# Dense feed-forward weight stream: each half now carries four rows of k with gate and up columns side by side, loaded by two DMAs and consumed by full-bank matmuls

A Trainium2 kernel in raw Bass, reviewed for correctness before it was run.

## The reference

~~~python
import math
import jax, jax.numpy as jnp
from jax import lax
import numpy as np
D_MODEL = 1024
BATCH = 1
SEQ = 256
DEPTH = 2
N_HEADS = 8
HEAD_DIM = 64
V_HEAD_DIM = 2 * HEAD_DIM
ATTN_QK_W = N_HEADS * 2 * HEAD_DIM
ATTN_V_W = N_HEADS * V_HEAD_DIM
Q_BLOCK = 128
CONV_W = 1024
CONV_K = 3
NUM_BUCKETS = 32
MAX_DISTANCE = 128
FF_DENSE = 2816
N_EXPERTS = 8
TOP_K = 2
FF_EXPERT = 3584
RMS_EPS = 1e-6
IN_W = 2 * ATTN_QK_W + ATTN_V_W + 3 * CONV_W + 2 * D_MODEL
N_DENSE_LAYERS = (DEPTH + 1) // 2
N_MOE_LAYERS = DEPTH // 2
kernel_name = "hybrid_diffattn_shortconv_moe_trunk"
def lambda_init_fn(layer_idx):
    return 0.8 - 0.6 * math.exp(-0.3 * layer_idx)
def rmsnorm(x, g):
    xf = x.astype(jnp.float32)
    y = xf * lax.rsqrt(jnp.mean(xf * xf, axis=-1, keepdims=True) + RMS_EPS)
    return (y * g.astype(jnp.float32)).astype(x.dtype)
def t5_causal_bucket(dist):
    max_exact = NUM_BUCKETS // 2
    is_small = dist < max_exact
    d = jnp.maximum(dist, 1).astype(jnp.float32)
    large = max_exact + (jnp.log(d / max_exact) / math.log(MAX_DISTANCE / max_exact)
                         * (NUM_BUCKETS - max_exact)).astype(jnp.int32)
    large = jnp.minimum(large, NUM_BUCKETS - 1)
    return jnp.where(is_small, dist, large)
def diff_attention(q, k, v, bias_dist, lam, lam_init, subln_g):
    B, S = q.shape[0], q.shape[1]
    nblk = S // Q_BLOCK
    scale = HEAD_DIM ** -0.5
    qb = q.reshape(B, nblk, Q_BLOCK, N_HEADS, 2, HEAD_DIM).swapaxes(0, 1)
    kf = k.astype(jnp.float32)
    vf = v.astype(jnp.float32)
    kpos = jnp.arange(S, dtype=jnp.int32)
    g = subln_g.astype(jnp.float32) * (1.0 - lam_init)
    def one_block(args):
        blk, qblk = args
        qpos = blk * Q_BLOCK + jnp.arange(Q_BLOCK, dtype=jnp.int32)
        dist = qpos[:, None] - kpos[None, :]
        bias = bias_dist[:, jnp.maximum(dist, 0)]
        s = jnp.einsum('bqhmd,bkhmd->bhmqk', qblk.astype(jnp.float32) * scale, kf)
        s = s + bias[None, :, None]
        s = jnp.where(dist >= 0, s, -jnp.inf)
        p = jax.nn.softmax(s, axis=-1)
        w = p[:, :, 0] - lam * p[:, :, 1]
        o = jnp.einsum('bhqk,bkhe->bqhe', w, vf)
        o = o * lax.rsqrt(jnp.mean(o * o, axis=-1, keepdims=True) + RMS_EPS) * g
        return o
    out = lax.map(one_block, (jnp.arange(nblk, dtype=jnp.int32), qb))
    return out.swapaxes(0, 1).reshape(B, S, ATTN_V_W).astype(q.dtype)
def short_gated_conv(h, gate_b, gate_c, conv_w):
    u = gate_c * h
    up = jnp.pad(u, ((0, 0), (CONV_K - 1, 0), (0, 0)))
    S = h.shape[1]
    y = conv_w[0] * up[:, 0:S] + conv_w[1] * up[:, 1:S + 1] + conv_w[2] * up[:, 2:S + 2]
    return gate_b * y
def swiglu(h, w_gu, w_down):
    gu = h @ w_gu
    g, u = jnp.split(gu, 2, axis=-1)
    return (jax.nn.silu(g) * u) @ w_down
def moe_swiglu(h, router_w, w_gu, w_down):
    B, S, D = h.shape
    xf = h.reshape(B * S, D)
    logits = (xf @ router_w).astype(jnp.float32)
    top_v, top_i = lax.top_k(logits, TOP_K)
    gates = jax.nn.softmax(top_v, axis=-1)
    cw = jnp.sum(jax.nn.one_hot(top_i, N_EXPERTS, dtype=jnp.float32) * gates[..., None], axis=1)
    cw = cw.astype(h.dtype)
    out = jnp.zeros_like(xf)
    for e in range(N_EXPERTS):
        out = out + cw[:, e:e + 1] * swiglu(xf, w_gu[e], w_down[e])
    return out.reshape(B, S, D)
def setup_inputs(seed: int = 0) -> dict:
    key = jax.random.key(seed)
    ks = jax.random.split(key, 17)
    f32 = jnp.float32
    nrm = lambda k, shape, s: (jax.random.normal(k, shape, f32) * s)
    x = jax.random.normal(ks[0], (BATCH, SEQ, D_MODEL), f32)
    rel_bias = nrm(ks[1], (NUM_BUCKETS, N_HEADS), 0.5)
    mix_norm_g = 1.0 + nrm(ks[2], (DEPTH, D_MODEL), 0.02)
    w_in = nrm(ks[3], (DEPTH, D_MODEL, IN_W), D_MODEL ** -0.5)
    lam_qk = nrm(ks[4], (DEPTH, 4, HEAD_DIM), 0.1)
    subln_g = 1.0 + nrm(ks[5], (DEPTH, V_HEAD_DIM), 0.02)
    conv_w = nrm(ks[6], (DEPTH, CONV_K, CONV_W), CONV_K ** -0.5)
    w_o_attn = nrm(ks[7], (DEPTH, ATTN_V_W, D_MODEL), ATTN_V_W ** -0.5)
    w_o_conv = nrm(ks[8], (DEPTH, CONV_W, D_MODEL), CONV_W ** -0.5)
    w_o = nrm(ks[9], (DEPTH, D_MODEL, D_MODEL), D_MODEL ** -0.5)
    ffn_norm_g = 1.0 + nrm(ks[10], (DEPTH, D_MODEL), 0.02)
    dense_w_gate_up = nrm(ks[11], (N_DENSE_LAYERS, D_MODEL, 2 * FF_DENSE), D_MODEL ** -0.5)
    dense_w_down = nrm(ks[12], (N_DENSE_LAYERS, FF_DENSE, D_MODEL), FF_DENSE ** -0.5)
    router_w = nrm(ks[13], (N_MOE_LAYERS, D_MODEL, N_EXPERTS), D_MODEL ** -0.5)
    expert_w_gate_up = nrm(ks[14], (N_MOE_LAYERS, N_EXPERTS, D_MODEL, 2 * FF_EXPERT), D_MODEL ** -0.5)
    expert_w_down = nrm(ks[15], (N_MOE_LAYERS, N_EXPERTS, FF_EXPERT, D_MODEL), FF_EXPERT ** -0.5)
    final_norm_g = 1.0 + nrm(ks[16], (D_MODEL,), 0.02)
    return {"x": x, "rel_bias": rel_bias, "mix_norm_g": mix_norm_g, "w_in": w_in,
            "lam_qk": lam_qk, "subln_g": subln_g, "conv_w": conv_w,
            "w_o_attn": w_o_attn, "w_o_conv": w_o_conv, "w_o": w_o,
            "ffn_norm_g": ffn_norm_g, "dense_w_gate_up": dense_w_gate_up,
            "dense_w_down": dense_w_down, "router_w": router_w,
            "expert_w_gate_up": expert_w_gate_up, "expert_w_down": expert_w_down,
            "final_norm_g": final_norm_g}
def reference(x, rel_bias, mix_norm_g, w_in, lam_qk, subln_g, conv_w, w_o_attn, w_o_conv, w_o,
              ffn_norm_g, dense_w_gate_up, dense_w_down, router_w, expert_w_gate_up,
              expert_w_down, final_norm_g):
    B, S, D = x.shape
    dists = jnp.arange(S, dtype=jnp.int32)
    bias_dist = rel_bias.astype(jnp.float32)[t5_causal_bucket(dists)].T
    offs = np.cumsum([ATTN_QK_W, ATTN_QK_W, ATTN_V_W, CONV_W, CONV_W, CONV_W, D_MODEL]).tolist()
    for l in range(DEPTH):
        h = rmsnorm(x, mix_norm_g[l])
        z = h @ w_in[l]
        q, k, v, ch, cb, cc, ga, gc = jnp.split(z, offs, axis=-1)
        q = q.reshape(B, S, N_HEADS, 2, HEAD_DIM)
        k = k.reshape(B, S, N_HEADS, 2, HEAD_DIM)
        v = v.reshape(B, S, N_HEADS, V_HEAD_DIM)
        lq = lam_qk[l].astype(jnp.float32)
        lam_init = lambda_init_fn(l)
        lam = jnp.exp(jnp.sum(lq[0] * lq[1])) - jnp.exp(jnp.sum(lq[2] * lq[3])) + lam_init
        a = diff_attention(q, k, v, bias_dist, lam, lam_init, subln_g[l])
        c = short_gated_conv(ch, cb, cc, conv_w[l])
        merged = jax.nn.sigmoid(ga) * (a @ w_o_attn[l]) + jax.nn.sigmoid(gc) * (c @ w_o_conv[l])
        x = x + merged @ w_o[l]
        h = rmsnorm(x, ffn_norm_g[l])
        if l % 2 == 0:
            f = swiglu(h, dense_w_gate_up[l // 2], dense_w_down[l // 2])
        else:
            f = moe_swiglu(h, router_w[l // 2], expert_w_gate_up[l // 2], expert_w_down[l // 2])
        x = x + f
    return rmsnorm(x, final_norm_g)
_drawn_inputs = setup_inputs
def setup_inputs(seed=0):
    import zlib
    import numpy as np
    out = dict(_drawn_inputs(seed))
    spreads = {}
    factors = {}
    for name, (base, spread) in spreads.items():
        noise = np.random.default_rng([zlib.crc32(name.encode()), seed]).standard_normal(out[name].shape)
        drawn = base * np.exp(spread * noise) if base else spread * noise
        out[name] = __import__('jax').numpy.asarray(drawn.astype(out[name].dtype))
    for name, factor in factors.items():
        out[name] = (out[name] * factor).astype(out[name].dtype)
    return out
~~~

## The kernel before

This version passed the check below.

Parts that the change does not touch are left out, as marked.

~~~python
import math
from contextlib import ExitStack
import concourse.bass as bass
from concourse import mybir
P = 128
F32 = mybir.dt.float32
F32R = mybir.dt.float32r
I32 = mybir.dt.int32
ALU = mybir.AluOpType
ACT = mybir.ActivationFunctionType
AX = mybir.AxisListType.X
D = 1024
SEQ = 256
TT = SEQ // P
KC = D // P
HEADS = 8
HD = 64
NBUCKETS = 32
EPS = 1e-6
DEPTH = 2
FF = 2816
FE = 3584
EXPERTS = 8
CHUNK = 512
HALF = 2048
RAW = 6
SPLIT = 3
FFW = 256
FSTEPS = FF // FFW
MSTEPS = FE // CHUNK
SLOTS = 3
COLS = EXPERTS + SLOTS + 1
LINE = 384
BIG = 1e30
MIX_HALVES = 44
DENSE_HALVES = 3 * FSTEPS
BLOCK_HALVES = 6 * MSTEPS
CYCLES = BLOCK_HALVES // RAW
# ... lines 39 to 41 left out
UNIT = [("q", 0), ("k", 0), ("v", 0), ("q", 1), ("k", 1), ("v", 1), ("ch", 0), ("cc", 0), ("cb", 0),
        ("ch", 1), ("cc", 1), ("cb", 1), ("ga", 0), ("ga", 1), ("gc", 0), ("gc", 1),
        ("conv", 0), ("conv", 1), ("attn", 0), ("attn", 1), ("wo", 0), ("wo", 1)]
UNITS = len(UNIT)
W_IN_COL = {"q": 0, "k": D, "v": 2 * D, "ch": 3 * D, "cb": 4 * D, "cc": 5 * D, "ga": 6 * D, "gc": 7 * D}
S_CONV, S_ATTN, S_WO = (2 * UNIT.index((kind, 0)) for kind in ("conv", "attn", "wo"))
# ... lines 48 to 66 left out
JOBS = mixer_jobs()
JOB_BANKS = {"scores": (4, 5), "turn_w": (6,), "values": (7,), "turn_a": (6,),
             "turn_qk": (4, 5), "turn_u": (4, 5), "turn_b": (4, 5), "turn_m": (6, 7)}
TURNS_OF_ROWS = ("turn_qk", "turn_u", "turn_b")
# ... lines 71 to 80 left out
BANK_AT, JOB_BEFORE, BANK_USES, LAST_JOB = count_bank_uses()
ROW_UNITS = [("q", 0), ("k", 0), ("q", 1), ("k", 1), ("cb", 0), ("cb", 1)]
ACT_ROWS = {(layer, u): 2 * (6 * layer + i + 1) for layer in range(DEPTH) for i, u in enumerate(ROW_UNITS)}
NORM_AT = {0: 0, 1: MIX_HALVES, 2: MIX0[1], 3: MOE0}
NORM_BANK = {0: 0, 1: 4, 2: 0, 3: 4}
X_ADDS = {1: 4, 2: 8, 3: 12}
def lambda_init(layer):
    return 0.8 - 0.6 * math.exp(-0.3 * layer)
def build(nc, x, rel_bias, mix_norm_g, w_in, lam_qk, subln_g, conv_w, w_o_attn, w_o_conv, w_o,
          ffn_norm_g, dense_gu, dense_down, router_w, expert_gu, expert_down, final_norm_g,
          bucket_of, out):
    lines = nc.dram_tensor("bias_lines", (HEADS, P, LINE), F32, kind="Internal").ap()
    with ExitStack() as ctx:
        def sb(name, shape, dt=F32):
            return ctx.enter_context(nc.sbuf_tensor(name, shape, dt))
        def sem(name):
            return ctx.enter_context(nc.semaphore(name))
# ... lines 98 to 100 left out
        X = sb("X", [P, TT, D])
# ... lines 102 to 139 left out
        head_nwi = sb("head_nwi", [P, 2], I32)
        rtr = sb("rtr", [P, KC * EXPERTS])
        rtr_parts = sb("rtr_parts", [P, KC, 2, EXPERTS], F32R)
        logits = sb("logits", [P, TT, EXPERTS])
        beats = sb("beats", [P, TT, EXPERTS, EXPERTS])
        ties = sb("ties", [P, TT, EXPERTS, EXPERTS])
        earlier = sb("earlier", [P, EXPERTS, EXPERTS])
        rank = sb("rank", [P, TT, EXPERTS])
        chosen = sb("chosen", [P, 2, TT, EXPERTS])
# ... lines 149 to 168 left out
        bank = [ctx.enter_context(nc.psum_tensor(f"bank{b}", [P, CHUNK], F32)) for b in range(8)]
# ... lines 170 to 184 left out
        bucket = prob[0:NBUCKETS + 1, 0, :]
        lam_flat = k_buf[:, 0:DEPTH * 4 * HD]
        lamq = lam_flat.rearrange("p (l i d) -> p l i d", l=DEPTH, i=4)
        ffT_hi, ffT_lo = cT_hi[:, 0:CHUNK], cT_lo[:, 0:CHUNK]
        y_hi, y_lo = cT_hi[:, CHUNK:CHUNK + D], cT_lo[:, CHUNK:CHUNK + D]
        pick_r = cT_hi[:, 1536:1792].rearrange("p (t j) -> p t j", t=TT)
        spread_r = cT_hi[:, 1792:2048].rearrange("p (t j) -> p t j", t=TT)
        pick = prob[:, 0, 0:256].rearrange("p (t j) -> p t j", t=TT)
        xg_hi, xg_lo = hT_hi[:, 0:D], hT_lo[:, 0:D]
        hr_hi, hr_lo = tok_d(aT_hi), tok_d(aT_lo)
        x_in = [sem(f"x_in{t}") for t in range(TT)]
        relb_in, bucket_in, lam_in, sub_in, conv_in, rtr_in, gain_in = (
            sem(n) for n in ("relb_in", "bucket_in", "lam_in", "sub_in", "conv_in", "rtr_in", "gain_in"))
        line_out, bias_in, out_sent = sem("line_out"), sem("bias_in"), sem("out_sent")
        landed = [sem(f"landed{i}") for i in range(RAW)]
        early_in = {MOE0 + i: sem(f"early_in{i}") for i in range(RAW // 2, RAW)}
        hi_ready, lo_ready, half_used = sem("hi_ready"), sem("lo_ready"), sem("half_used")
        bank_full = {b: sem(f"bank_full{b}") for b in (4, 5, 6, 7)}
        const_ready = sem("const_ready")
        conv_ps, conv_sb = sem("conv_ps"), sem("conv_sb")
        sum_ps = sem("sum_ps")
        line_ps, line_sb, relb_ready = sem("line_ps"), sem("line_sb"), sem("relb_ready")
        gsub_ready, scaled = sem("gsub_ready"), sem("scaled")
        lam_sums, lam_exp = sem("lam_sums"), sem("lam_exp")
        dve_step = sem("dve_step")
        pool_step = sem("pool_step")
        x_new = sem("x_new")
        ss_ready, hrow_ready, norm_ps = sem("ss_ready"), sem("hrow_ready"), sem("norm_ps")
        hT_hi_ready, hT_lo_ready = sem("hT_hi_ready"), sem("hT_lo_ready")
        act_rows, dve_rows = sem("act_rows"), sem("dve_rows")
        qk_ready, v_ready, ch_ready = sem("qk_ready"), sem("v_ready"), sem("ch_ready")
# ... lines 216 to 228 left out
        route_ready, moe_init = sem("route_ready"), sem("moe_init")
        e_silu, e_rows, e_turn, e_hi, e_lo = sem("e_silu"), sem("e_rows"), sem("e_turn"), sem("e_hi"), sem("e_lo")
        y_hi_ready, y_lo_ready, scatter_ps, x_add = sem("y_hi_ready"), sem("y_lo_ready"), sem("scatter_ps"), sem("x_add")
        pick_r_ready, pick_ready = sem("pick_r_ready"), sem("pick_ready")
        spread_ps, spread_ready = sem("spread_ps"), sem("spread_ready")
        gather_ps, xg_act, xg_dve = sem("gather_ps"), sem("xg_act"), sem("xg_dve")
        col_ready, moe_step = sem("col_ready"), sem("moe_step")
        early_raw = {MOE0 + RAW // 2: v_buf[:, :],
                     MOE0 + RAW // 2 + 1: bias[:, :, :].rearrange("p h j -> p (h j)")[:, 0:HALF],
                     MOE0 + RAW // 2 + 2: k_buf[:, :]}
        def load_half(sp, n, src, cyc=0, slot_free=False):
            if n >= RAW and not slot_free:
                sp.wait_ge(lo_ready, n - RAW + 1 + RAW * cyc)
            dst = w_raw[:, n % RAW, :]
            sp.dma_start(dst.rearrange("p (a b) -> p a b", a=src.shape[1]), src).then_inc(landed[n % RAW], 16)
        def load_early(sp, n, src):
            sp.wait_ge(lo_ready, n - RAW + 1)
            sp.sem_inc(landed[n % RAW], 16)
            dst = early_raw[n]
            sp.dma_start(dst.rearrange("p (a b) -> p a b", a=src.shape[1]), src).then_inc(early_in[n], 16)
        def split_hi(act, n, cyc=0, early=False):
            act.wait_ge(landed[n % RAW], 16 * (n // RAW + 1) + 16 * cyc)
            if early:
                act.wait_ge(early_in[n], 16)
            if n >= SPLIT:
                act.wait_ge(half_used, n - SPLIT + 1 + RAW * cyc)
            act.activation(w_hi[:, n % SPLIT, :], early_raw[n] if early else w_raw[:, n % RAW, :],
                           ACT.Copy).then_inc(hi_ready, 1)
        def split_lo(eng, n, cyc=0, early=False):
            eng.wait_ge(hi_ready, n + 1 + RAW * cyc)
            eng.tensor_tensor(w_lo[:, n % SPLIT, :], early_raw[n] if early else w_raw[:, n % RAW, :], w_hi[:, n % SPLIT, :],
                              ALU.subtract).then_inc(lo_ready, 1)
        def product(pe, dst, hi, lo, whi, wlo, first, last):
            pe.matmul(dst, hi, whi, start=first, stop=False, skip_group_check=True)
            pe.matmul(dst, hi, wlo, start=False, stop=False, skip_group_check=True)
            return pe.matmul(dst, lo, whi, start=False, stop=last, skip_group_check=True)
        def half_parts(n, rows_, c):
            a = w_hi[:, n % SPLIT, :].rearrange("p (k c) -> p k c", k=rows_)[:, c]
            b = w_lo[:, n % SPLIT, :].rearrange("p (k c) -> p k c", k=rows_)[:, c]
            return a, b
        def unit_out(eng, layer, u):
            kind, i = UNIT[u]
            if kind in ("q", "k", "cb"):
                eng.wait_ge(act_rows, ACT_ROWS[layer, (kind, i)])
# ... lines 273 to 298 left out
        def rows_turned(eng, layer, s):
            past = [j for t in range(s) for j in JOBS[t] if j[0] in TURNS_OF_ROWS]
            if past:
                job_in_bank(eng, layer, past[-1], 5)
        def cols_of(w, c0, hf):
            return w.rearrange("(k p) n -> p k n", p=P)[:, 4 * hf:4 * hf + 4, c0:c0 + CHUNK]
        def mixer_source(layer, s):
            u, hf = unit_of(s)
# ... lines 307 to 309 left out
            return cols_of({"conv": w_o_conv, "attn": w_o_attn, "wo": w_o}[kind][layer], CHUNK * i, hf)
        gu_view = dense_gu[0].rearrange("(k p) (two n) -> p k two n", p=P, two=2)
        down_view = dense_down[0].rearrange("(j p) n -> p j n", p=P)
        def bank_quads(b):
# ... lines 314 to 316 left out
        def _(sp):
            for t in range(TT):
                sp.dma_start(X[:, t, :], x[0, P * t:P * t + P, :]).then_inc(x_in[t], 16)
            sp.dma_start(gain, mix_norm_g[0].partition_broadcast(P)).then_inc(gain_in, 16)
            load_half(sp, 0, mixer_source(0, 0))
            load_half(sp, 1, mixer_source(0, 1))
            sp.dma_start(relb[0:NBUCKETS, :], rel_bias).then_inc(relb_in, 16)
            sp.dma_start(bucket, bucket_of).then_inc(bucket_in, 16)
            sp.dma_start(conv_rows[:, :], conv_w.rearrange("l w (c p) -> (l w c) p", p=P)).then_inc(conv_in, 16)
            load_half(sp, 2, mixer_source(0, 2))
            sp.dma_start(lam_flat, lam_qk.rearrange("l i d -> (l i d)").partition_broadcast(P)).then_inc(lam_in, 16)
            sp.dma_start(gsub[:, :, :].rearrange("p l e -> p (l e)"),
                         subln_g.rearrange("l e -> (l e)").partition_broadcast(P)).then_inc(sub_in, 16)
            for s in range(3, RAW + 2):
                load_half(sp, s, mixer_source(0, s))
            sp.wait_ge(line_out, 16 * 2)
            for c0, j0, n in ((0, SEQ - 1, P), (P, SEQ - 1 - P, 2 * P)):
                sp.dma_start(bias[:, :, c0:c0 + n],
                             bass.AP(tensor=lines.tensor, offset=j0,
                                     ap=[[LINE - 1, P], [P * LINE, HEADS], [1, n]])).then_inc(bias_in, 16)
            for s in range(RAW + 2, MIX_HALVES):
                load_half(sp, s, mixer_source(0, s))
            n = DENSE0
            for hf in range(2):
                load_half(sp, n + hf, gu_view[:, :, hf, 0:FFW])
            with sp.Fori(0, (FSTEPS - 1) // 2) as it:
                for i in range(2):
                    m = 2 * it + 1 + i
                    for hf in range(2):
                        load_half(sp, n + 2 + 3 * i + hf, gu_view[:, :, hf, bass.ds(FFW * m, FFW)], it)
                    load_half(sp, n + 4 + 3 * i, down_view[:, bass.ds(2 * (m - 1), 2), :], it)
            load_half(sp, n + DENSE_HALVES - 1, down_view[:, 2 * (FSTEPS - 1):2 * FSTEPS, :])
            for s in range(MIX_HALVES):
                load_half(sp, MIX0[1] + s, mixer_source(1, s))
            def stream_expert(e, b, opening=False):
                gu = expert_gu[0, e].rearrange("(k p) (two n) -> p k two n", p=P, two=2)
                down = expert_down[0, e].rearrange("(j p) n -> p j n", p=P)
                def gate_up(i, m):
                    return gu[:, 4 * (i % 2):4 * (i % 2) + 4, i // 2, bass.ds(CHUNK * m, CHUNK)]
                def down_rows(i, m):
                    return down[:, bass.ds(4 * m + 2 * i, 2), :]
                def load_step(m, cyc):
                    for i in range(4):
                        load_half(sp, MOE0 + 4 + i, gate_up(i, m), cyc)
                    for i in range(2):
                        load_half(sp, MOE0 + 8 + i, down_rows(i, m - 1), cyc)
                for i in range(3):
                    load_half(sp, MOE0 + i, gate_up(i, 0), CYCLES * b)
                if opening:
                    job_in_bank(sp, 1, ("values", HEADS - 1), 7)
# ... lines 367 to 371 left out
                    for i in range(2, 4):
                        load_half(sp, MOE0 + 4 + i, gate_up(i, 1))
                    load_half(sp, MOE0 + 8, down_rows(0, 0))
                    load_half(sp, MOE0 + 9, down_rows(1, 0), slot_free=True)
                    for i in range(2):
                        load_half(sp, MOE0 + 10 + i, gate_up(i, 2), slot_free=True)
                    for i in range(2, 4):
                        load_half(sp, MOE0 + 10 + i, gate_up(i, 2))
                    for i in range(2):
                        load_half(sp, MOE0 + 14 + i, down_rows(i, 1))
                    with sp.Fori(3, MSTEPS) as m:
                        load_step(m, m - 1)
                else:
                    load_half(sp, MOE0 + 3, gate_up(3, 0), CYCLES * b)
                    with sp.Fori(1, MSTEPS) as m:
                        load_step(m, CYCLES * b + m - 1)
                for i in range(2):
                    load_half(sp, MOE0 + BLOCK_HALVES - 2 + i, down_rows(i, MSTEPS - 1), CYCLES * b)
            stream_expert(0, 0, opening=True)
            with sp.Fori(1, EXPERTS) as b:
# ... lines 392 to 394 left out
            with sp.If(last >= EXPERTS):
                with sp.Fori(EXPERTS, last + 1) as b:
                    e = sp.value_load(ctl_i[0:1, bass.ds(b - (EXPERTS - 1), 1)], min_val=0, max_val=EXPERTS - 1)
                    stream_expert(e, b)
            for t in range(TT):
# ... lines 400 to 403 left out
        def _(pool):
# ... lines 405 to 412 left out
            pool.iota(iota_1[:, :], pattern=[[1, P]], base=1, channel_multiplier=0,
                      allow_small_or_imprecise_dtypes=True).then_inc(const_ready, 1)
            pool.affine_select(out=earlier[:, :, :], in_=ones[:, 0:EXPERTS * EXPERTS].rearrange("p (e j) -> p e j", e=EXPERTS),
                               compare_op=ALU.is_gt, fill=0.0, base=0,
                               pattern=[[1, EXPERTS], [-1, EXPERTS]], channel_multiplier=0).then_inc(const_ready, 1)
# ... lines 418 to 422 left out
            def norm_split(q):
                pool.wait_ge(lo_ready, NORM_AT[q] + 1)
                split_lo(pool, NORM_AT[q] + 1)
            norm_split(0)
# ... lines 427 to 491 left out
        def _(act):
            def bias_lines():
                for h in range(HEADS):
                    act.wait_ge(line_ps, h + 1)
                    act.activation(bias[:, h, :], bank[4 + h % 4][:, 0:LINE], ACT.Copy).then_inc(line_sb, 1)
                    if h == 0:
                        act.wait_ge(conv_ps, 1)
                        act.activation(convT[:, :, :, :].rearrange("p l w c -> p (l w c)"),
                                       bank[4][:, LINE:LINE + DEPTH * 3 * KC], ACT.Copy).then_inc(conv_sb, 1)
                    if h % 4 == 3:
                        act.wait_ge(line_sb, h + 1)
# ... lines 503 to 515 left out
                act.activation(part[:, :], X[:, t, :], ACT.Square,
                               accum_out=ssq[:, t:t + 1]).then_inc(ss_ready, 1)
            def norm_hi(q, t):
                for g in range(2):
                    act.wait_ge(norm_ps, 4 * q + 2 * t + g + 1)
                    act.activation(k_tok(hT_hi)[:, 4 * g:4 * g + 4, P * t:P * t + P],
                                   bank_quads(NORM_BANK[q] + 2 * t + g), ACT.Copy).then_inc(hT_hi_ready, 1)
            def norm(q):
                norm_sums(q, 0)
                if q == 0:
                    norm_sums(q, 1)
                    split_hi(act, 0)
                    norm_hi(q, 0)
                    split_hi(act, 1)
                else:
                    split_hi(act, NORM_AT[q] + 1)
                    norm_hi(q, 0)
                    norm_sums(q, 1)
                norm_hi(q, 1)
            def next_gain(q, source):
                act.wait_ge(hrow_ready, 2 * q)
                act.wait_ge(cT_lo_ready, q + 1)
                act.dma_start(gain, source.partition_broadcast(P)).then_inc(gain_in, 16)
            def mixer(layer):
                n0 = MIX0[layer]
                for s in range(MIX_HALVES + 1):
                    if s < MIX_HALVES - 1:
                        split_hi(act, n0 + s + 2)
                    if s == 38 and layer == 1:
                        act.wait_ge(rtr_in, 16)
                        act.activation(rtr_parts[:, :, 0, :], rtr[:, :].rearrange("p (k e) -> p k e", e=EXPERTS),
                                       ACT.Copy).then_inc(rtr_hi_ready, 1)
                    if s == 2 and layer == 0:
                        bias_lines()
                    if s == 30 and layer == 0:
                        next_gain(1, ffn_norm_g[0])
                    if s == 30 and layer == 1:
                        next_gain(3, ffn_norm_g[1])
                        act.dma_start(rtr[:, :].rearrange("p (k e) -> p k e", e=EXPERTS),
                                      router_w[0].rearrange("(k p) e -> p k e", p=P)).then_inc(rtr_in, 16)
                    for kind, i in JOBS[s - 1] if s else []:
                        if kind == "scores":
                            act.wait_ge(biased, HEADS * layer + i + 1)
                            for t, c0, c1 in ((0, 0, P), (1, P, LINE)):
                                for m in range(2):
                                    act.activation(prob[:, m, c0:c1], prob[:, m, c0:c1], ACT.Exp,
                                                   bias=nmax[:, 2 * t + m:2 * t + m + 1],
                                                   accum_out=psum_row[:, 2 * t + m:2 * t + m + 1]).then_inc(exp_ready, 1)
                    for u in range(UNITS):
# ... lines 565 to 570 left out
                        if kind != "cc":
                            act.wait_ge(half_used, n0 + s)
                        if kind in ("q", "k", "cb"):
                            rows_turned(act, layer, s)
# ... lines 575 to 638 left out
                            act.activation(k_tok(cT_hi)[:, 4 * i:4 * i + 4, :], yTv, ACT.Copy).then_inc(cT_hi_ready, 1)
                        if kind == "turn_m":
                            for t in range(TT):
                                full(6 + t)
                                act.activation(k_tok(hT_hi)[:, 4 * i:4 * i + 4, P * t:P * t + P], bank_quads(6 + t),
                                               ACT.Copy).then_inc(mT_hi_ready, 1)
            def dense():
                def silu(m):
                    for t in range(TT):
                        act.wait_ge(d_rows, 2 * m + 1)
                        act.activation(tok_c(part)[:, t, 0:FFW], bank[t][:, 0:FFW], ACT.Silu).then_inc(d_silu, 1)
                def turn_hi(m):
                    act.wait_ge(d_turn, m + 1)
                    act.activation(ffT_hi, bank[2][:, :], ACT.Copy).then_inc(d_hi, 1)
                n0 = DENSE0
                split_hi(act, n0 + 2)
                act.wait_ge(half_used, n0 + 2)
                silu(0)
                split_hi(act, n0 + 3)
                with act.Fori(0, (FSTEPS - 1) // 2) as it:
                    for i in range(2):
                        m = 2 * it + 1 + i
                        n = n0 + 2 + 3 * i
                        split_hi(act, n + 2, it)
                        turn_hi(m - 1)
                        split_hi(act, n + 3, it)
                        split_hi(act, n + 4, it)
                        act.wait_ge(half_used, n + 2 + RAW * it)
                        silu(m)
                turn_hi(FSTEPS - 1)
            def experts():
                act.wait_ge(hrow_ready, 8)
                for t in range(TT):
                    act.activation(hr_hi[:, t, :], hrow[:, t, :], ACT.Copy).then_inc(hr_hi_ready, 1)
                split_hi(act, MOE0 + 2)
                act.wait_ge(gap_ready, 1)
                act.activation(gap[:, :], gap[:, :], ACT.Exp).then_inc(gap_exp, 1)
                act.wait_ge(seats_ready, 1)
                act.activation(places[:, :, :].rearrange("p a e -> p (a e)"), bank[5][:, 0:3 * EXPERTS],
                               ACT.Copy).then_inc(places_out, 1)
                def gathered(g):
                    for i, b, dst in ((0, 6, xg_hi[:, 0:CHUNK]), (2, 3, xg_lo[:, 0:CHUNK])):
                        act.wait_ge(gather_ps, 4 * g + i + 1)
                        act.activation(dst, bank[b][:, :], ACT.Copy).then_inc(xg_act, 1)
                def take_y(b):
                    act.wait_ge(half_used, MOE0 + BLOCK_HALVES * b)
# ... lines 685 to 694 left out
                def block(b, opening=False, closing=False):
                    c = CYCLES * b
                    if not opening:
                        split_hi(act, MOE0, c)
                        split_hi(act, MOE0 + 1, c)
                        take_y(b)
                        split_hi(act, MOE0 + 2, c)
                    for i in range(3, 6):
                        split_hi(act, MOE0 + i, c, early=opening)
                    act.wait_ge(half_used, MOE0 + 4 + BLOCK_HALVES * b)
                    silu(b, 0)
# ... lines 706 to 709 left out
                    with act.Fori(1, MSTEPS) as m:
                        cm = c + m - 1
                        split_hi(act, MOE0 + 6, cm)
                        turn_hi(b, m - 1)
                        for i in range(7, 11):
                            split_hi(act, MOE0 + i, cm)
                        act.wait_ge(half_used, MOE0 + 8 + RAW * cm)
                        silu(b, m)
                        split_hi(act, MOE0 + 11, cm)
                    turn_hi(b, MSTEPS - 1)
                    if not closing:
# ... lines 721 to 750 left out
        def _(dve):
# ... lines 752 to 772 left out
            def add_sums(q, t):
                if t == 0:
                    dve.wait_ge(sum_ps, q)
                else:
                    dve.wait_ge(half_used, NORM_AT[q])
                for hf in range(2):
                    b = 4 + 2 * t + hf if q == 2 else 2 * hf + t
# ... lines 780 to 788 left out
            def norm(q):
# ... lines 790 to 799 left out
                norm_lo(q, 1)
                dve.wait_ge(lo_ready, NORM_AT[q] + 2)
            def mixer(layer):
                n0 = MIX0[layer]
                for s in range(MIX_HALVES + 1):
# ... lines 805 to 826 left out
                    for u in range(UNITS):
# ... lines 828 to 834 left out
                        if kind in ("cc", "conv", "attn"):
                            dve.wait_ge(half_used, n0 + s)
                        if kind == "cc":
                            dve.wait_ge(ch_ready, 4 * layer + 2 * i + 2)
# ... lines 839 to 985 left out
            def experts():
# ... lines 987 to 991 left out
                def make_pick(g, rest_only=False):
                    dve.tensor_copy(seat[:, :], seats[:, :, bass.ds(g, 1)].rearrange("p c o -> p (c o)")).then_inc(col_ready, 1)
                    dve.wait_ge(col_ready, g + 1)
                    for t in range(TT):
# ... lines 996 to 1000 left out
                def gathered(g):
                    for i, b, dst in ((1, 7, xg_hi[:, CHUNK:D]), (3, 6, xg_lo[:, CHUNK:D])):
                        dve.wait_ge(gather_ps, 4 * g + i + 1)
                        dve.tensor_copy(dst, bank[b][:, :]).then_inc(xg_dve, 1)
                def take_y(b):
                    for hf in range(2):
# ... lines 1007 to 1097 left out
        def _(pe):
            def bias_lines():
# ... lines 1100 to 1104 left out
                for h in range(HEADS):
# ... lines 1106 to 1109 left out
                    pe.matmul(bank[4 + h % 4][:, 0:LINE], relb_bc[0:NBUCKETS + 1, h, :], bucket,
                              start=True, stop=True).then_inc(line_ps, 1)
            def norm_turn(q, t):
                pe.wait_ge(hrow_ready, 2 * q + t + 1)
                for g in range(2):
# ... lines 1115 to 1118 left out
            def mixer(layer):
                n0 = MIX0[layer]
                def half(s, tiles, chunks=range(4)):
                    u, hf = unit_of(s)
                    hi, lo = {"conv": (k_tok(cT_hi), k_tok(cT_lo)),
                              "attn": (k_tok(aT_hi), k_tok(aT_lo))}.get(UNIT[u][0], (k_tok(hT_hi), k_tok(hT_lo)))
                    pe.wait_ge(lo_ready, n0 + s + 1)
                    for t in tiles:
                        for c in chunks:
# ... lines 1128 to 1133 left out
                for s in range(MIX_HALVES):
# ... lines 1135 to 1145 left out
                    if s in (1, MIX_HALVES - 1):
                        for t in range(TT):
# ... lines 1148 to 1150 left out
                            if s == 1 and t == 0:
                                half(s, (t,), (0, 1))
                                norm_turn(2 * layer, 1)
                                ins = half(s, (t,), (2, 3))
                            else:
# ... lines 1156 to 1205 left out
                            pe.wait_ge(wgtT_ready, head + 1)
                            pe.wait_ge(v_ready, 4 * layer + (2 if i < 4 else 4))
                            e = slice(P * i, P * i + P)
                            pe.matmul(bank[7][:, 0:P], wgtT[:, 0:P], v_rows[:, 0, e], start=True, stop=True)
                            pe.matmul(bank[7][:, P:2 * P], wgtT[:, P:2 * P], v_rows[:, 0, e], start=True, stop=False)
                            pe.matmul(bank[7][:, P:2 * P], wgtT[:, 2 * P:LINE], v_rows[:, 1, e], start=False,
                                      stop=True).then_inc(bank_full[7], 1)
                        if kind == "turn_a":
                            pe.wait_ge(arow_ready, 2 * head + 2)
                            for t in range(TT):
                                ins = pe.transpose(bank[6][:, P * t:P * t + P], arow[:, t, :], ident[:, :])
                            ins.then_inc(bank_full[6], 1)
            def dense():
                n0 = DENSE0
                hi, lo = k_tok(hT_hi), k_tok(hT_lo)
                def tile_half(n, hf, t, chunks=range(KC)):
                    for k in chunks:
                        whi, wlo = half_parts(n + hf, KC, k)
                        ins = product(pe, bank[t][:, FFW * hf:FFW * (hf + 1)], hi[:, k, P * t:P * t + P],
                                      lo[:, k, P * t:P * t + P], whi, wlo, k == 0, k == KC - 1)
                    return ins
                def first_gate_up(n):
                    norm_turn(1, 0)
                    for t in range(TT):
                        pe.wait_ge(hT_lo_ready, 4 + 2 * (t + 1))
                        pe.wait_ge(lo_ready, n + 1)
                        tile_half(n, 0, t)
                        pe.wait_ge(lo_ready, n + 2)
                        if t == 0:
                            tile_half(n, 1, t, range(0, KC // 2))
                            norm_turn(1, 1)
                            tile_half(n, 1, t, range(KC // 2, KC))
                        else:
                            ins = tile_half(n, 1, t)
                    ins.then_inc(half_used, 2)
                def gate_up(n, cyc):
                    for hf in range(2):
                        pe.wait_ge(lo_ready, n + hf + 1 + RAW * cyc)
                        for t in range(TT):
                            ins = tile_half(n, hf, t)
                        ins.then_inc(half_used, 1)
                def turn(m):
                    pe.wait_ge(d_rows, 2 * m + 3)
                    for t in range(TT):
                        for j in range(2):
                            ins = pe.transpose(bank[2][:, SEQ * j + P * t:SEQ * j + P * t + P],
                                               tok_c(rows)[:, t, P * j:P * j + P], ident[:, :])
                    ins.then_inc(d_turn, 1)
                def down(n, cyc, m, closing=False):
                    pe.wait_ge(lo_ready, n + 1 + RAW * cyc)
                    pe.wait_ge(d_lo, m + 2)
                    for t in range(TT):
                        for j in range(2):
                            whi, wlo = half_parts(n, 2, j)
                            at = slice(SEQ * j + P * t, SEQ * j + P * t + P)
                            for hf in range(2):
                                cols = slice(CHUNK * hf, CHUNK * (hf + 1))
                                ins = product(pe, bank[4 + 2 * t + hf][:, :], ffT_hi[:, at], ffT_lo[:, at],
                                              whi[:, cols], wlo[:, cols], False, False)
                        if closing and t == 0:
                            ins.then_inc(sum_ps, 1)
                    ins.then_inc(half_used, 1)
                first_gate_up(n0)
                for b in range(4, 8):
                    pe.matmul(bank[b][:, :], zero_r[:, 0:P], zero_r[:, :], start=True, stop=False, skip_group_check=True)
                turn(0)
                with pe.Fori(0, (FSTEPS - 1) // 2) as it:
                    for i in range(2):
                        m = 2 * it + 1 + i
                        gate_up(n0 + 2 + 3 * i, it)
                        down(n0 + 4 + 3 * i, it, m - 1)
                        turn(m)
                down(n0 + DENSE_HALVES - 1, 0, FSTEPS - 1, closing=True)
            def experts():
                pe.wait_ge(rtr_lo_ready, 1)
                hi, lo = k_tok(hT_hi), k_tok(hT_lo)
                for t in range(TT):
                    norm_turn(3, t)
                    pe.wait_ge(hT_lo_ready, 12 + 2 * (t + 1))
                    for k in range(KC):
                        at = slice(P * t, P * t + P)
                        pe.matmul(bank[t][:, 0:2 * EXPERTS], hi[:, k, at],
                                  rtr_parts[:, k, :, :].rearrange("p a e -> p (a e)"),
                                  start=k == 0, stop=False, skip_group_check=True)
                        ins = pe.matmul(bank[t][:, 0:EXPERTS], lo[:, k, at], rtr_parts[:, k, 0, :],
                                        start=False, stop=k == KC - 1, skip_group_check=True)
                    ins.then_inc(logits_ps, 1)
                pe.wait_ge(mask_ready, 1)
                pe.wait_ge(const_ready, 4)
                for dst, terms in ((slice(0, 8), ((before, 0),)), (slice(8, 16), ((ones, 0), (before, 1))),
                                   (slice(16, 24), ((ones, 0), (ones, 1)))):
                    for i, (left, t) in enumerate(terms):
                        ins = pe.matmul(bank[5][:, dst], left[:, :], mask[:, t, :], start=i == 0, stop=i == len(terms) - 1)
                ins.then_inc(place_ps, 1)
                def gather(g):
                    pe.wait_ge(pick_r_ready, 2 * g + 2)
                    for i, (src, k0, b) in enumerate(((hr_hi, 0, 6), (hr_hi, 4, 7), (hr_lo, 0, 3), (hr_lo, 4, 6))):
# ... lines 1303 to 1309 left out
                        ins.then_inc(gather_ps, 1)
                def up(n, cyc, b):
                    for hf in range(2):
                        pe.wait_ge(lo_ready, n + hf + 1 + RAW * cyc)
                        for c in range(4):
                            k = 4 * hf + c
# ... lines 1316 to 1319 left out
                def turn(b, m):
# ... lines 1321 to 1323 left out
                    ins.then_inc(e_turn, 1)
                def down(n, cyc, b, m):
                    pe.wait_ge(e_lo, MSTEPS * b + m + 2)
                    for i in range(2):
                        pe.wait_ge(lo_ready, n + i + 1 + RAW * cyc)
                        for j in range(2):
                            whi, wlo = half_parts(n + i, 2, j)
# ... lines 1331 to 1417 left out
_INS = ["x", "rel_bias", "mix_norm_g", "w_in", "lam_qk", "subln_g", "conv_w", "w_o_attn", "w_o_conv", "w_o",
        "ffn_norm_g", "dense_w_gate_up", "dense_w_down", "router_w", "expert_w_gate_up", "expert_w_down",
        "final_norm_g"]
def kernel(**inputs):
# ... lines 1422 to 1426 left out
    for name in _INS:
        arrays[f"in_{name}"] = np.ascontiguousarray(inputs[name])
        args.append(nc.dram_tensor(f"in_{name}", arrays[f"in_{name}"].shape, F32, kind="ExternalInput").ap())
    arrays["bucket_of"] = bucket_lines()
    args.append(nc.dram_tensor("bucket_of", arrays["bucket_of"].shape, F32, kind="ExternalInput").ap())
    out = nc.dram_tensor("out", (1, SEQ, D), F32, kind="ExternalOutput").ap()
# ... lines 1433 to 1435 left out
~~~

## The change

The dense layer used to stream one half of gate weights and one half of up weights per step, so each matmul covered only 256 columns. Now each half holds four of the eight k chunks, with the 256 gate and 256 up columns adjacent, so that one matmul fills a whole 512-column bank. Two DMAs fill such a half: the gate part counts on `landed` and the up part on a new per-slot semaphore `up_in`, and `split_gate_up` waits for both. SP adds 16 to `up_in` for the two halves at the end of the rolled loop that are not gate/up halves, so that ACT's loop body keeps uniform thresholds.

~~~diff
--- before.py
+++ after.py
@@ -196,8 +196,9 @@
         relb_in, bucket_in, lam_in, sub_in, conv_in, rtr_in, gain_in = (
             sem(n) for n in ("relb_in", "bucket_in", "lam_in", "sub_in", "conv_in", "rtr_in", "gain_in"))
         line_out, bias_in, out_sent = sem("line_out"), sem("bias_in"), sem("out_sent")
         landed = [sem(f"landed{i}") for i in range(RAW)]
+        up_in = [sem(f"up_in{i}") for i in range(RAW)]
         early_in = {MOE0 + i: sem(f"early_in{i}") for i in range(RAW // 2, RAW)}
         hi_ready, lo_ready, half_used = sem("hi_ready"), sem("lo_ready"), sem("half_used")
         bank_full = {b: sem(f"bank_full{b}") for b in (4, 5, 6, 7)}
         const_ready = sem("const_ready")
@@ -240,8 +241,14 @@
             if n >= RAW and not slot_free:
                 sp.wait_ge(lo_ready, n - RAW + 1 + RAW * cyc)
             dst = w_raw[:, n % RAW, :]
             sp.dma_start(dst.rearrange("p (a b) -> p a b", a=src.shape[1]), src).then_inc(landed[n % RAW], 16)
+        def load_gate_up(sp, n, hf, c0, cyc=0):
+            sp.wait_ge(lo_ready, n + hf - RAW + 1 + RAW * cyc)
+            slot = (n + hf) % RAW
+            dst = w_raw[:, slot, :].rearrange("p (k two c) -> p k two c", k=4, two=2)
+            for two, done in ((0, landed[slot]), (1, up_in[slot])):
+                sp.dma_start(dst[:, :, two, :], gu_view[:, 4 * hf:4 * hf + 4, two, bass.ds(c0, FFW)]).then_inc(done, 16)
         def load_early(sp, n, src):
             sp.wait_ge(lo_ready, n - RAW + 1)
             sp.sem_inc(landed[n % RAW], 16)
             dst = early_raw[n]
@@ -253,8 +260,12 @@
             if n >= SPLIT:
                 act.wait_ge(half_used, n - SPLIT + 1 + RAW * cyc)
             act.activation(w_hi[:, n % SPLIT, :], early_raw[n] if early else w_raw[:, n % RAW, :],
                            ACT.Copy).then_inc(hi_ready, 1)
+        def split_gate_up(act, n, cyc=0):
+            earlier = 1 if n >= DENSE0 + RAW else 0
+            act.wait_ge(up_in[n % RAW], 16 * (earlier + 1) + 16 * cyc)
+            split_hi(act, n, cyc)
         def split_lo(eng, n, cyc=0, early=False):
             eng.wait_ge(hi_ready, n + 1 + RAW * cyc)
             eng.tensor_tensor(w_lo[:, n % SPLIT, :], early_raw[n] if early else w_raw[:, n % RAW, :], w_hi[:, n % SPLIT, :],
                               ALU.subtract).then_inc(lo_ready, 1)
@@ -337,15 +348,17 @@
             for s in range(RAW + 2, MIX_HALVES):
                 load_half(sp, s, mixer_source(0, s))
             n = DENSE0
             for hf in range(2):
-                load_half(sp, n + hf, gu_view[:, :, hf, 0:FFW])
+                load_gate_up(sp, n, hf, 0)
             with sp.Fori(0, (FSTEPS - 1) // 2) as it:
                 for i in range(2):
                     m = 2 * it + 1 + i
                     for hf in range(2):
-                        load_half(sp, n + 2 + 3 * i + hf, gu_view[:, :, hf, bass.ds(FFW * m, FFW)], it)
+                        load_gate_up(sp, n + 2 + 3 * i, hf, FFW * m, it)
                     load_half(sp, n + 4 + 3 * i, down_view[:, bass.ds(2 * (m - 1), 2), :], it)
+            for s in (DENSE_HALVES - 1, DENSE_HALVES):
+                sp.sem_inc(up_in[(n + s) % RAW], 16)
             load_half(sp, n + DENSE_HALVES - 1, down_view[:, 2 * (FSTEPS - 1):2 * FSTEPS, :])
             for s in range(MIX_HALVES):
                 load_half(sp, MIX0[1] + s, mixer_source(1, s))
             def stream_expert(e, b, opening=False):
@@ -527,9 +540,9 @@
                     split_hi(act, 0)
                     norm_hi(q, 0)
                     split_hi(act, 1)
                 else:
-                    split_hi(act, NORM_AT[q] + 1)
+                    (split_gate_up if q == 1 else split_hi)(act, NORM_AT[q] + 1)
                     norm_hi(q, 0)
                     norm_sums(q, 1)
                 norm_hi(q, 1)
             def next_gain(q, source):
@@ -539,9 +552,9 @@
             def mixer(layer):
                 n0 = MIX0[layer]
                 for s in range(MIX_HALVES + 1):
                     if s < MIX_HALVES - 1:
-                        split_hi(act, n0 + s + 2)
+                        (split_gate_up if n0 + s + 2 == DENSE0 else split_hi)(act, n0 + s + 2)
                     if s == 38 and layer == 1:
                         act.wait_ge(rtr_in, 16)
                         act.activation(rtr_parts[:, :, 0, :], rtr[:, :].rearrange("p (k e) -> p k e", e=EXPERTS),
                                        ACT.Copy).then_inc(rtr_hi_ready, 1)
@@ -650,20 +663,20 @@
                 def turn_hi(m):
                     act.wait_ge(d_turn, m + 1)
                     act.activation(ffT_hi, bank[2][:, :], ACT.Copy).then_inc(d_hi, 1)
                 n0 = DENSE0
-                split_hi(act, n0 + 2)
+                split_gate_up(act, n0 + 2)
                 act.wait_ge(half_used, n0 + 2)
                 silu(0)
-                split_hi(act, n0 + 3)
+                split_gate_up(act, n0 + 3)
                 with act.Fori(0, (FSTEPS - 1) // 2) as it:
                     for i in range(2):
                         m = 2 * it + 1 + i
                         n = n0 + 2 + 3 * i
                         split_hi(act, n + 2, it)
                         turn_hi(m - 1)
-                        split_hi(act, n + 3, it)
-                        split_hi(act, n + 4, it)
+                        split_gate_up(act, n + 3, it)
+                        split_gate_up(act, n + 4, it)
                         act.wait_ge(half_used, n + 2 + RAW * it)
                         silu(m)
                 turn_hi(FSTEPS - 1)
             def experts():
@@ -1217,27 +1230,25 @@
                             ins.then_inc(bank_full[6], 1)
             def dense():
                 n0 = DENSE0
                 hi, lo = k_tok(hT_hi), k_tok(hT_lo)
-                def tile_half(n, hf, t, chunks=range(KC)):
-                    for k in chunks:
-                        whi, wlo = half_parts(n + hf, KC, k)
-                        ins = product(pe, bank[t][:, FFW * hf:FFW * (hf + 1)], hi[:, k, P * t:P * t + P],
+                def tile_half(n, hf, t):
+                    for c in range(4):
+                        k = 4 * hf + c
+                        whi, wlo = half_parts(n + hf, 4, c)
+                        ins = product(pe, bank[t][:, :], hi[:, k, P * t:P * t + P],
                                       lo[:, k, P * t:P * t + P], whi, wlo, k == 0, k == KC - 1)
                     return ins
                 def first_gate_up(n):
                     norm_turn(1, 0)
                     for t in range(TT):
                         pe.wait_ge(hT_lo_ready, 4 + 2 * (t + 1))
                         pe.wait_ge(lo_ready, n + 1)
                         tile_half(n, 0, t)
+                        if t == 0:
+                            norm_turn(1, 1)
                         pe.wait_ge(lo_ready, n + 2)
-                        if t == 0:
-                            tile_half(n, 1, t, range(0, KC // 2))
-                            norm_turn(1, 1)
-                            tile_half(n, 1, t, range(KC // 2, KC))
-                        else:
-                            ins = tile_half(n, 1, t)
+                        ins = tile_half(n, 1, t)
                     ins.then_inc(half_used, 2)
                 def gate_up(n, cyc):
                     for hf in range(2):
                         pe.wait_ge(lo_ready, n + hf + 1 + RAW * cyc)
~~~

## The check

The check is the build for the chip, then a run in the instruction-level simulator with its race detector on. The run must end, and the outputs must be finite and agree with the reference within bounds. The ways it can end:

A. it passes
B. a data race: two accesses to the same memory (SBUF, PSUM or DRAM) that nothing orders, a PSUM bank conflict among them
C. a semaphore race: a wait that different increments can meet, or an increment or clear that is not ordered with a wait and can change what the wait sees
D. deadlock or hang: instructions wait on each other for ever, whether the build finds the cycle, the simulator stops, or the run times out
E. NaN or inf turns up in an output or on the way
F. wrong values: finite, but they differ from the reference by more than the check allows
G. a read of memory that was never written or still holds another tile's data, or an access out of bounds
H. the build refuses the kernel: no space, an operand or instruction that the hardware rules do not allow, or a check of the builder such as low-precision accumulation
I. the chip stops the program with an error

## The review, before the run

Halves are numbered globally. From MIX_HALVES = 44 and DENSE_HALVES = 33, DENSE0 is 44, the last down half is 76 and MIX0[1] is 77.

**Layout and indices, safe.** The slot splits as 2048 = 4·2·256. Source and destination are both [128, 4, 256]. `half_parts(n + hf, 4, c)` gives 512 columns, gate then up, matching `bank[t][:, 0:FFW]` in `silu`. With `k = 4 * hf + c`, start falls on k = 0 and stop on k = 7, in one bank per tile.

**PSUM reuse, safe.** The first half now writes the whole of `bank[t]`. `turn(m)` waits for `d_rows` at 2m+3 before the next `gate_up`, so the rows of step m have left the bank. `silu` already waited for both halves through `half_used`.

**`first_gate_up`, safe.** `norm_turn(1, 1)` moves ahead of the wait for half 45. ACT splits half 45 before `norm_sums(q, 1)`, and Pool finishes it independently of that transpose. No new cycle appears. `half_used` still rises by 2.

**`w_raw` reuse, safe.** One wait, `lo_ready >= n + hf - RAW + 1 + RAW * cyc`, precedes both DMAs into a slot.

**Totals of `up_in`, correct.**
- Slot 2: half 44 gives 16, then 50 + 6·it gives 32 + 16·it, and the waits match.
- Slot 3: one load and one wait, both at 16.
- Slot 1: 16 + 16·it on both sides.
- Slots 4 and 5: five loads each, 80. ACT's last trip applies `split_gate_up` to halves 76 and 77 and waits for 96. The two `sem_inc` calls supply the missing 16. Nothing starves.

**Order of those `sem_inc` calls, doubtful.** `sp.sem_inc(up_in[(n + s) % RAW], 16)` targets slots 4 and 5. It comes straight after the loop and before the final `load_half`.

The last wait SP passed is the one for half 75: `lo_ready >= 75 - 6 + 1 = 70`. That proves only that halves 0..69 are split. Half 70 (slot 4) and half 71 (slot 5) may still be in flight or unsplit.

At that moment `up_in[4]` can be 64, from halves 46, 52, 58 and 64. ACT waits for half 70 at it = 3, i = 1, with n + 3 = 52: 16·2 + 16·3 = 80. Two increments can lift 64 to 80: completion of half 70's up DMA, or SP's `sem_inc`. Nothing orders them against each other or against the wait.

If `sem_inc` comes first, ACT passes the `up_in` wait. The `landed[4]` wait then covers only the gate DMA. ACT could read up columns that the DMA is still writing. Slot 5 repeats this: half 71 waits for 80, and `sem_inc` can lift 64 to 80.

`load_early` in the same file shows the safe form: it waits `lo_ready >= n - RAW + 1` before its `sem_inc`. Here the increments would need `lo_ready` at 71 for slot 4 and 72 for slot 5. The final `load_half` waits for 71, but it comes after both increments. Even behind it, slot 5 would remain uncovered.

If PE paces the run, half 70 will probably have landed and the values come out right. A detector working from ordering should still object to the wait, and it meets the wait before the read of `w_raw`. If it judged only by actual timing, the version could pass. A data race on `w_raw` is the second form of the same defect.

**Numerics.** The split and the three products are unchanged. Accumulation over k keeps its order.

Least trusted place: the two unguarded `sem_inc` calls on `up_in`.

A 11%, B 8%, C 75%, D 2%, E 0.5%, F 1%, G 1%, H 1%, I 0.5%.

Forecast: C.

## The result

The version failed with a semaphore race.

~~~text
SemaphoreRace: SP (I-238) increments semaphore 122:up_in4 from 80 to 96 and is not ordered after Activation (I-1922)'s wait for it >= 80, which can be met by SP (I-174) (incremented it to 80) and also by this update: on hardware the wait may pass after either.
~~~

## The repair

A later version passed the same check. Against the failing version:

~~~diff
--- before.py
+++ after.py
@@ -350,23 +350,24 @@
             n = DENSE0
             for hf in range(2):
                 load_gate_up(sp, n, hf, 0)
             with sp.Fori(0, (FSTEPS - 1) // 2) as it:
                 for i in range(2):
                     m = 2 * it + 1 + i
                     for hf in range(2):
                         load_gate_up(sp, n + 2 + 3 * i, hf, FFW * m, it)
                     load_half(sp, n + 4 + 3 * i, down_view[:, bass.ds(2 * (m - 1), 2), :], it)
-            for s in (DENSE_HALVES - 1, DENSE_HALVES):
-                sp.sem_inc(up_in[(n + s) % RAW], 16)
             load_half(sp, n + DENSE_HALVES - 1, down_view[:, 2 * (FSTEPS - 1):2 * FSTEPS, :])
+            sp.sem_inc(up_in[(n + DENSE_HALVES - 1) % RAW], 16)
             for s in range(MIX_HALVES):
                 load_half(sp, MIX0[1] + s, mixer_source(1, s))
+                if s == 0:
+                    sp.sem_inc(up_in[(n + DENSE_HALVES) % RAW], 16)
             def stream_expert(e, b, opening=False):
                 gu = expert_gu[0, e].rearrange("(k p) (two n) -> p k two n", p=P, two=2)
                 down = expert_down[0, e].rearrange("(j p) n -> p j n", p=P)
                 def gate_up(i, m):
                     return gu[:, 4 * (i % 2):4 * (i % 2) + 4, i // 2, bass.ds(CHUNK * m, CHUNK)]
                 def down_rows(i, m):
                     return down[:, bass.ds(4 * m + 2 * i, 2), :]
                 def load_step(m, cyc):
                     for i in range(4):
~~~

## Why

**The fault.** It lies in these lines and where they stand:

`for s in (DENSE_HALVES - 1, DENSE_HALVES):`
`sp.sem_inc(up_in[(n + s) % RAW], 16)`

SP runs them straight after the dense loop. With DENSE0 = 44 and DENSE_HALVES = 33 they add 16 to slots 76 % 6 = 4 and 77 % 6 = 5. They make up for halves 76 and 77, which have no up DMA but are split by `split_gate_up` in ACT's last trip.

**Counts on slot 4.** Real up DMAs go to halves 46, 52, 58, 64 and 70, which makes 80. ACT waits for 16 on half 46 before its loop. In the loop, `split_gate_up(act, n + 3, it)` with i = 1 has n + 3 = 52, so `16 * (earlier + 1) + 16 * cyc` gives 32 + 16·it. Those waits are 32, 48, 64, 80 and 96, for halves 52, 58, 64, 70 and 76. The totals agree; the order does not hold.

**What SP knows at the `sem_inc`.** Its last wait is that of half 75 (51 with it = 4) in `load_half`: `lo_ready` at least 51 - 6 + 1 + 24 = 70. This shows that halves 0 to 69 have been split. It says nothing of ACT's wait for half 70.

While that wait is open, `up_in[4]` can stand at 64. Either the up DMA of half 70 or the `sem_inc` can lift it to 80. The message says this: the wait for 80 "can be met by SP (I-174) (incremented it to 80) and also by this update". The counts make I-174 the up DMA of half 70 and I-238 the `sem_inc`.

In the run the DMA came first, since I-238 took the value "from 80 to 96". The checker objected to the missing order, not to a wrong value.

**The repair.** Two moves remove the fault.

- `sp.sem_inc(up_in[(n + DENSE_HALVES - 1) % RAW], 16)` now follows the `load_half` of half 76, which waits for `lo_ready` at 76 - 6 + 1 = 71. That count needs half 70 split. `split_lo` waits for `hi_ready`, which comes from the activation behind ACT's wait for 80, so the increment is ordered after that wait.
- The slot 5 increment moves behind the `load_half` with s = 0 of the second mixer. That is half 77, which waits for 72, so half 71 has been split. Placing it with the first would not do: 71 does not cover half 71, whose wait on `up_in[5]` is also 80.

This is a cure. After it, only the real DMA can lift either semaphore from 64 to 80, and the increments still reach the 96 that ACT needs. They cannot starve ACT, because neither load that now precedes them waits for halves 76 or 77. Every changed line of the repair belongs to this fault.

**Not settled.** The message names only `up_in4`. That slot 5 had the same fault follows from the counts; no run shows it reported. Whether the tool would also have reported a data race on `w_raw` is not run.

## On a chip

It could do harm on a chip: if the `sem_inc` lands while the up DMA of half 70 is still writing, ACT can pass its waits and split stale up columns, which can give wrong values with no error. The Trainium skill, "DMA: Bandwidth & Descriptors", says that only a DMA's full count of 16 means its data has landed and that DMAs are not ordered against each other, so the gate DMA's `landed` wait does not cover the up part. Half 70 is issued five halves before half 75, so the harm needs its up DMA to be still in flight once half 69 has been split, which is possible where the loads pace the run; no chip run is shown.

## The review in hindsight

The review forecast C and named the cause. The deciding step was to stop at "Order of those `sem_inc` calls, doubtful" after the totals had balanced, and to ask what SP had proved by then. It took the last wait, `lo_ready` at 70, compared it with half 70, and found that 64 could become 80 in two ways. The message gives the same semaphore, the same threshold and the same two increments.

It also compared the new lines with `load_early`, which waits on `lo_ready` before its `sem_inc`. It said that a place behind the final `load_half` would still leave slot 5 uncovered. The repair bears this out by placing the second increment behind the next load.

It rightly treated a data race on `w_raw` as a second form of the same defect. No real flaw shows in the reasoning on the fault.

## What to carry to other kernels

When a manual increment makes up for a transfer that a rolled loop's uniform thresholds expect, matching totals are not enough. Take the last wait the incrementing engine has passed, turn it into an item number, and check that it covers the consumer's previous wait on that same semaphore. Do this for each slot separately, because neighbouring slots may need thresholds one apart. Check that the increment sits behind a wait that proves the earlier threshold was already consumed, and that this wait does not itself depend on the increment.
